# A change to a kernel

A Trainium2 kernel in raw Bass. Each change is traced through the code before it is run; then its result is given, and at the end why.

## The inputs

From the reference program:

~~~python
D_MODEL = 1024
BATCH = 1
SEQ = 256
DEPTH = 2
GRID_W = 64
CTX_LEN = 256
HEAD_DIM = 64
MIX_W = D_MODEL
Q_BLOCK = 128
ROPE_THETA = 10000.0
DIFF_HEADS = MIX_W // 2 // (2 * HEAD_DIM)
DIFF_QK = DIFF_HEADS * 2 * HEAD_DIM
DIFF_V = DIFF_HEADS * 2 * HEAD_DIM
GQA_HEADS = MIX_W // 2 // HEAD_DIM
GQA_KV_HEADS = max(1, GQA_HEADS // 4)
GQA_GROUP = GQA_HEADS // GQA_KV_HEADS
GQA_Q = GQA_HEADS * HEAD_DIM
GQA_KV_W = GQA_KV_HEADS * HEAD_DIM
AB_Q = DIFF_QK + GQA_Q
AB_KV = DIFF_QK + DIFF_V + 2 * GQA_KV_W
AB_OUT = DIFF_V + GQA_Q
WINDOW = 128
WIN_HEADS = MIX_W // 2 // HEAD_DIM
WIN_KV_HEADS = max(1, WIN_HEADS // 4)
WIN_GROUP = WIN_HEADS // WIN_KV_HEADS
WIN_Q = WIN_HEADS * HEAD_DIM
WIN_KV_W = WIN_KV_HEADS * HEAD_DIM
NA_HEADS = MIX_W // 2 // HEAD_DIM
NA_W = NA_HEADS * HEAD_DIM
NA_ROWS_MAX = 8
NA_COLS = 16
CD_Q = WIN_Q + NA_W
CD_KV = 2 * WIN_KV_W + 2 * NA_W
CD_OUT = WIN_Q + NA_W
N_GROUPS = 4
EXPERTS_PER_GROUP = 8
TOP_K_IN_GROUP = 2
MOE_BLOCK = 128
def setup_inputs(seed=0):
    out = dict(first_inputs(seed))
    for name, value in second_inputs(seed + 1).items():
        if name != "x":
            out[name + "_2"] = value
    return out
def setup_inputs(seed=0):
    import zlib
    import numpy as np
    out = dict(_drawn_inputs(seed))
    spreads = {}
    factors = {'mod_b': 5.454,
     'diff_lambda': 7.594,
     'diff_subln_g': 52.28,
     'gqa_qk_g': 63.425,
     'cd_w_out': 4.265,
     'win_sink': 40.815,
     'na_rpb': 51.881,
     'moe_b_group': 64.0,
     'moe_b_router': 54.472,
     'attn_sinks_2': 8.0}
    for name, (base, spread) in spreads.items():
        noise = np.random.default_rng([zlib.crc32(name.encode()), seed]).standard_normal(out[name].shape)
        drawn = base * np.exp(spread * noise) if base else spread * noise
        out[name] = jnp.asarray(drawn.astype(out[name].dtype))
    for name, factor in factors.items():
        out[name] = (out[name] * factor).astype(out[name].dtype)
    return out
~~~

## The kernel

This version passes the check below. Parts that the changes do not touch are left out, as marked.

~~~python
from contextlib import ExitStack
import numpy as np
import concourse.bass as bass
from concourse import mybir
ALU = mybir.AluOpType
ACT = mybir.ActivationFunctionType
AX = mybir.AxisListType
F32 = mybir.dt.float32
I32 = mybir.dt.int32
U32 = mybir.dt.uint32
P = 128
D = 1024
KC = D // P
TS = 256
HD = 64
DEPTH = 2
NE = 32
CAP = 64
FH = 512
RING = 6
NBLK = 48
FFN = 2816
FC = FFN // P
ALPHA = (2.0 * DEPTH) ** 0.25
SCALE = HD ** -0.5
# ... lines 26 to 29 left out
    parts, at = [], 0
# ... lines 31 to 66 left out
def program(nc, A, out):
    stack = ExitStack()
    with stack:
# ... lines 70 to 93 left out
        sinks = sb("sinks", [P, 24])
        convw = sb("convw", [P, DEPTH, 3, 4])
        bgr = sb("bgr", [P, 36])
        neglam = sb("neglam", [P, 4])
        small = sb("small", [P, 64])
# ... lines 99 to 104 left out
        PS = stack.enter_context(nc.psum_tensor("PS", [P, 8, 512], F32))
# ... lines 106 to 110 left out
        def CR(name, n):
            return C(name).rearrange("p (t k) -> p t k", t=n)
        ident = C("ident")
        def carve(at, *shape):
            n = int(np.prod(shape))
            v = W[:, at:at + n]
            names = "abcd"[:len(shape)]
            if len(shape) > 1:
                v = v.rearrange(f"p ({' '.join(names)}) -> p {' '.join(names)}",
                                **{names[i]: shape[i] for i in range(len(shape) - 1)})
            return v
        tiles = []
        def cols(name, w, n0, n=512):
            tiles.append((name, lambda r, n=n: r[:, 0:KC * n].rearrange("p (c n) -> p c n", c=KC),
                          w[:, n0:n0 + n].rearrange("(c p) n -> p c n", p=P)))
# ... lines 126 to 132 left out
        for l in range(DEPTH):
# ... lines 134 to 139 left out
            else:
                for n0, n in ((0, 512), (512, 512), (1024, 256), (1280, 512), (1792, 512)):
                    cols("in1", w_in, n0, n)
            cols(f"out{l}", w_o, 0)
            cols(f"out{l}", w_o, 512)
# ... lines 145 to 156 stand in the diff
            for j in range(6):
                n = min(512, FFN - 512 * j)
                cols(f"ffn_gate_{l}", A["w_ffn_gate_2"][l], 512 * j, n)
                cols(f"ffn_up_{l}", A["w_ffn_up_2"][l], 512 * j, n)
# ... lines 161 to 174 left out
        class Chain:
            def __init__(self, eng, name):
                self.eng, self.sem, self.n = eng, sem(name), 0
            def __call__(self, ins):
                self.n += 1
                ins.then_inc(self.sem, 1)
# ... lines 181 to 188 left out
        def end_stage(eng, name):
            stage_count[name] = stage_count.get(name, 0) + 1
            eng.drain().then_inc(sem("stage_ended"), 1)
            eng.wait_ge(sem("stage_ended"), 4 * stage_count[name])
# ... lines 193 to 207 left out
        def proj_list(l):
            L = []
            def feat(tile, m, dst, n, rms=None, rope=False):
                L.append(dict(tile=tile, kind="f", m=m, dst=dst, n=n, rms=rms, rope=rope))
            def toks(tile, c0, n, dst, nt=4):
                for t in range(nt):
                    L.append(dict(tile=tile, kind="t", c0=c0, n=n, tt=t, dst=dst[:, t, 0:n], rms=None, rope=False))
# ... lines 215 to 235 left out
        PROJ = [proj_list(0), proj_list(1)]
        qa2 = carve(0, 4, TS)
        qc2 = carve(1024, 4, TS)
        kc2 = carve(2048, 4, TS)
        kd2 = carve(3072, 2, TS)
        kraw2 = carve(3584, TS)
        va2 = carve(3840, 2, P)
        vc2 = carve(4096, 2, 512)
        bh2 = carve(5120, 4, TS)
        bb2 = carve(6144, 4, TS)
        bc2 = carve(7168, 4, TS)
# ... lines 247 to 272 stand in the diff
        def halves(k):
            return slice(HD * k, HD * k + HD)
        def units_of(stage):
            U = []
            if stage == "att0":
                for t in range(4):
# ... lines 279 to 285 left out
                    for hq in range(8):
                        i = hq % 2
                        kv = hq // 4
# ... lines 289 to 292 left out
            elif stage == "att1":
                for t in range(2):
                    for hq in range(8):
                        i, kv = hq % 2, hq // 4
                        U.append(dict(comps=[(q1T[halves(i), hq // 2, t * P:t * P + P], kT[halves(i), 4 + kv, :])],
                                      n=512, mask=(CR("near", 2)[:, t, :], TS, 1.0), sink=sinks[:, hq:hq + 1],
                                      diff=False, pb=HD * i, dv=HD,
                                      v=[VS[:, kc, kv * HD:kv * HD + HD] for kc in range(4)],
                                      out=o1T[halves(i), hq // 2, t * P:t * P + P]))
                    for hn in range(8):
                        i = hn % 2
                        U.append(dict(comps=[(q1T[halves(i), 4 + hn // 2, t * P:t * P + P], kT[halves(i), hn // 2, :])],
                                      n=512, mask=(rpbT[:, t, hn, :], TS, 1.0), sink=None,
# ... lines 306 to 338 stand in the diff
            return b[:, :, c, :] if T == 512 else b[:, 0, c, :]
        X = dict(xrow=carve(0, 4, D), xe=carve(4096, KC, CAP), hid=carve(4608, 512), sil=carve(5120, 512),
                 hidT=carve(5632, 4, CAP), ysb=carve(5888, 2, 512), sel=carve(6912, 4, CAP),
                 y1=carve(7680, 2, D), y2=carve(9728, 2, D), tz=carve(11776, 2, 512))
        rb = 12800
        R = {}
# ... lines 345 to 353 left out
        def proj_total(L):
            nr, np_ = sum(e["rms"] is not None for e in L), sum(e["rope"] for e in L)
            return dict(mm=len(L), evacuated=len(L), squared=nr, stat=nr, root=nr, normed=nr, rotated=np_, roped=np_)
        def att_total(s):
            u, j = len(UNITS[s]), len(comp_unit[s])
            return dict(scores=j, max=j, exp=j, probs=u, transposed=u, turned=u, pv=u, out=u)
# ... lines 360 to 373 stand in the diff
        def sig(tag, what):
            return sem(f"{family[tag]}_{what}")
        def at(tag, what, v):
            base = 0
            for t, totals in FAMILIES[family[tag]]:
                if t == tag:
                    return sig(tag, what), base + v
                base += totals[what]
        @block.tensor
        def _(pe):
            taken = [0]
            def take(name):
                seq = taken[0]
                assert tiles[seq][0] == name, (tiles[seq][0], name)
                assert len(used) == seq
                g, slot, n, _ = slot_of(seq)
                pe.wait_ge(loaded(g, slot), 16 * n)
                taken[0] += 1
                return tiles[seq][1](ring[:, slot, :])
            def release(s, v):
                used.append((s, v))
# ... lines 395 to 406 left out
            def project(tag, L, tile_name, x, wide):
                n_rms = n_rope = 0
                w, cur = None, -1
# ... lines 410 to 429 left out
                for g, e in enumerate(L):
                    if e["tile"] != cur:
                        w, cur = take(tile_name), e["tile"]
# ... lines 433 to 456 left out
            def attention(stage):
                U, cu = UNITS[stage], comp_unit[stage]
                for i in range(len(U) + 3):
# ... lines 460 to 477 left out
                    if 0 <= i - 3 < len(U):
                        v = i - 3
                        u = U[v]
                        pe.wait_ge(*at(stage, "turned", v + 1))
                        if v >= NO[stage]:
                            pe.wait_ge(*at(stage, "out", v - NO[stage] + 1))
# ... lines 484 to 487 left out
                        mm.then_inc(sig(stage, "pv"), 1)
# ... lines 489 to 498 left out
            def out_proj(tag, tile_name, T, x):
                for g in range(KC):
                    if g % 4 == 0:
                        w = take(tile_name)
                    for c in range(KC):
                        mm = pe.matmul(PS[:, g, 0:T], w[:, c, (g % 4) * P:(g % 4) * P + P], x[:, c, 0:T],
                                       start=(c == 0), stop=(c == KC - 1))
# ... lines 506 to 511 stand in the diff
                    if c == 0:
                        pe.wait_ge(*at(tag, "z", per_chunk(c + 7)))
                    o = PS[:, 0, 0:T].rearrange("p (s t) -> p s t", s=2) if T == 512 else PS[:, 0, 0:T]
                    mm = pe.matmul(o, C("mean_d"), hv(T, c), start=(c == 0), stop=(c == KC - 1))
                mm.then_inc(sig(tag, "mean"), 1)
                for c in range(KC):
# ... lines 518 to 520 left out
                    mm.then_inc(sig(tag, "var"), 1)
# ... lines 522 to 618 left out
            project("proj1", PROJ[1], "in1", a, True)
            attention("att1")
            out_proj("mix1", "out1", TS, o1T)
# ... lines 622 to 651 stand in the diff
                g = 0
                for j in range(6):
                    nm = min(4, FC - 4 * j)
                    for part, nm_ in ((0, f"ffn_gate_{l}"), (1, f"ffn_up_{l}")):
                        w = take(nm_)
                        for m in range(nm):
# ... lines 658 to 660 left out
                            if j and part == 1:
                                pe.wait_ge(*at(tag, "hid", k - 3))
                            for c in range(KC):
                                mm = pe.matmul(PS[:, 4 * part + m, 0:TS], w[:, c, m * P:m * P + P], h[:, 0, c, :],
                                               start=(c == 0), stop=(c == KC - 1))
# ... lines 666 to 677 stand in the diff
                    release(sem(f"down_{l}"), j + 1)
                norm(f"down_{l}", TS, lambda c: KC)
            assert taken[0] == len(tiles)
        @block.scalar
        def _(act):
# ... lines 683 to 690 left out
            act.dma_start(small[:, 0:16], A["cT"]).then_inc(sem("c_loaded"), 16)
# ... lines 692 to 701 left out
            act.activation(neglam[:, 1:3], neglam[:, 1:3], ACT.Exp).then_inc(sem("lam_exp"), 1)
            end_stage(act, "act")
            def project(tag, L, dup, rpb=False):
# ... lines 705 to 744 left out
            def attention(stage):
                U, cu = UNITS[stage], comp_unit[stage]
                B = att_bufs(ATT)
                for i in range(len(U) + 3):
                    if i < len(U):
                        u = U[i]
                        for j in range(u["j0"], u["j1"]):
                            act.wait_ge(*at(stage, "max", j + 1))
                            if j >= 4:
                                act.wait_ge(*at(stage, "transposed", cu[j - 4] + 1))
                            src = B["Sm"][:, j % 2, 0:u["n"]] if u["mask"] else PS[:, j % 4, 0:u["n"]]
                            if u["sink"] is not None:
                                act.activation(small[:, 24 + j % 8:25 + j % 8], u["sink"], ACT.Exp,
                                               bias=small[:, 8 + j % 8:9 + j % 8])
                            act.activation(B["Pm"][:, j % 4, 0:u["n"]], src, ACT.Exp, bias=small[:, 8 + j % 8:9 + j % 8],
                                           scale=SCALE, accum_out=small[:, 16 + j % 8:17 + j % 8])\
                               .then_inc(sig(stage, "exp"), 1)
                    if 0 <= i - 2 < len(U):
                        v = i - 2
                        act.wait_ge(*at(stage, "transposed", v + 1))
                        if v >= 2:
                            act.wait_ge(*at(stage, "pv", v - 1))
                        act.activation(B["PT"][:, v % 2, 0:U[v]["n"]], PS[:, 4 + v % 2, 0:U[v]["n"]], ACT.Copy)\
                           .then_inc(sig(stage, "turned"), 1)
                    if 0 <= i - 3 < len(U):
                        v = i - 3
                        u = U[v]
                        act.wait_ge(*at(stage, "pv", v + 1))
# ... lines 773 to 778 stand in the diff
                for m in range(4):
                    act.wait_ge(sem("subln_stat"), m + 1)
                    act.activation(carve(2048 + m * 512, 512), PS[:, m, :], ACT.Sqrt, bias=C("eps_rms"))\
                       .then_inc(sem("subln_root"), 1)
                end_stage(act, "act")
            def gated(tag, l, T):
                for g in range(KC):
# ... lines 786 to 788 left out
                    for s in range(T // TS):
                        ins = act.activation(carve(13824 + (g % 2) * 512 + s * TS, TS), PS[:, g, s * TS:s * TS + TS],
                                             ACT.Copy, scale=mods[:, l, 2 * KC + g, s:s + 1])
                    ins.then_inc(sig(tag, "gated"), 1)
            def norm(tag, T, gain, bias, extra=None):
                for c in range(KC):
# ... lines 795 to 800 left out
                    act.activation(o, hv(T, c), ACT.Square).then_inc(sig(tag, "squared"), 1)
# ... lines 802 to 809 left out
            def moe(l):
# ... lines 811 to 832 left out
                with engine_loop(act, 0, pairs) as i:
                    for s in range(2):
# ... lines 835 to 837 left out
                        with engine_loop(act, 0, n) as k:
# ... lines 839 to 850 left out
                            act.activation(X["ysb"][:, s, :], PS[:, 6 + s, :], ACT.Copy).then_inc(sem(f"y_copied{l}"), 1)
                            act.wait_ge(sem(f"y_copied{l}"), j2)
                            act.sem_inc(sem("act_step"), 1)
                            for h2 in range(2):
                                act.dma_start(Yd[bass.ds(b0 * CAP + k * CAP, CAP), h2 * 512:h2 * 512 + 512],
                                              X["ysb"][h2 * CAP:h2 * CAP + CAP, s, :]).then_inc(sem(f"y_stored{l}_{s}"), 16)
                for s in range(2):
                    total = act.value_load(sub_i[0:1, 4, 2 + s:3 + s], min_val=2, max_val=NBLK + 1)
                    act.wait_ge(sem(f"y_stored{l}_{s}"), total * 32)
# ... lines 860 to 869 left out
            project("proj1", PROJ[1], (kraw, kT[:, 4:6, :], 512), rpb=True)
            attention("att1")
            gated("mix1", 1, TS)
# ... lines 873 to 888 stand in the diff
                    j, m = divmod(k, 4)
                    act.wait_ge(*at(tag, "mm", 8 * j + m + 1))
# ... lines 891 to 897 stand in the diff
        @block.vector
        def _(dve):
            link = Chain(dve, "dve_link")
            dve.wait_ge(sem("params"), 16 * 15)
            lv = carve(0, 4, HD)
            link(dve.tensor_tensor(carve(256, 2, HD), lv[:, 0:4:2, :], lv[:, 1:4:2, :], ALU.mult))
            dve.tensor_reduce(neglam[:, 1:3], carve(256, 2, HD), AX.X, ALU.add).then_inc(sem("lam_dot"), 1)
# ... lines 905 to 924 left out
            def project(tag, L):
                n_rms = n_rope = 0
                for g, e in enumerate(L):
                    if e["rms"] is not None:
                        dve.wait_ge(*at(tag, "root", n_rms + 1))
                        link(dve.reciprocal(rs_b[:, n_rms % 2, :], rs_b[:, n_rms % 2, :]))
                        dve.scalar_tensor_tensor(out=e["dst"], in0=e["dst"], scalar=qkg[:, e["rms"]:e["rms"] + 1],
                                                 in1=rs_b[:, n_rms % 2, :], op0=ALU.mult, op1=ALU.mult)\
                           .then_inc(sig(tag, "normed"), 1)
                        n_rms += 1
                    if e["rope"]:
                        d = e["dst"][:, 0:TS]
                        b = rp_b[:, n_rope % 2, :]
                        dve.wait_ge(*at(tag, "rotated", n_rope + 1))
                        dve.tensor_tensor(b, PS[:, 6 + n_rope % 2, 0:TS], C("sin"), ALU.mult)
                        link(dve.tensor_tensor(d, d, C("cos"), ALU.mult))
                        dve.tensor_tensor(d, d, b, ALU.add).then_inc(sig(tag, "roped"), 1)
                        n_rope += 1
            def attention(stage):
                U = UNITS[stage]
                B = att_bufs(ATT)
                S8 = lambda base, j: small[:, base + j % 8:base + j % 8 + 1]
                for i in range(len(U) + 1):
# ... lines 948 to 963 left out
                    if i >= 1:
                        pu = U[i - 1]
                        for j in range(pu["j0"], pu["j1"]):
                            dve.wait_ge(*at(stage, "exp", j + 1))
# ... lines 968 to 970 left out
                    if i < len(U):
                        link.wait(got_max)
                        for j in range(u["j0"], u["j1"]):
                            if u["sink"] is not None:
                                link(dve.tensor_scalar(S8(0, j), S8(0, j), SCALE, u["sink"], ALU.mult, ALU.max))
                                dve.tensor_scalar(S8(8, j), S8(0, j), -1.0, None, ALU.mult).then_inc(sig(stage, "max"), 1)
                            else:
                                dve.tensor_scalar(S8(8, j), S8(0, j), -SCALE, None, ALU.mult).then_inc(sig(stage, "max"), 1)
                    if i >= 1:
# ... lines 980 to 982 left out
                        if not pu["diff"]:
                            dve.tensor_scalar(p, p, S8(32, j), None, ALU.mult).then_inc(sig(stage, "probs"), 1)
                        else:
# ... lines 986 to 988 left out
                            dve.scalar_tensor_tensor(out=p, in0=B["Pm"][:, (j + 1) % 4, 0:n], scalar=S8(40, j + 1), in1=p,
                                                     op0=ALU.mult, op1=ALU.add).then_inc(sig(stage, "probs"), 1)
# ... lines 991 to 996 stand in the diff
                    r = carve(2048 + m * 512, 512)
                    link(dve.reciprocal(r, r))
# ... lines 999 to 1002 left out
            def residual(tag, T, gated):
                for g in range(KC):
# ... lines 1005 to 1012 left out
                    dve.scalar_tensor_tensor(out=hv(T, g), in0=hv(T, g), scalar=ALPHA, in1=o, op0=ALU.mult, op1=ALU.add)\
                       .then_inc(sig(tag, "z"), 1)
            def norm(tag, T):
# ... lines 1016 to 1019 left out
                for c in range(KC):
                    dve.tensor_tensor(hv(T, c), hv(T, c), o, ALU.subtract).then_inc(sig(tag, "centred"), 1)
# ... lines 1022 to 1028 left out
            def moe(l):
                T = 512 if l == 0 else TS
                nt = T // P
                L, f, A3 = R["L"][:, 0:nt], R["f"], R["A"]
# ... lines 1033 to 1154 left out
                for tt in range(nt):
                    ins = place_second(tt)
                ins.then_inc(sem(f"selected{l}"), 1)
                pairs = dve.value_load(np_i[0:1, 0:1], min_val=1, max_val=NE // 2)
                with engine_loop(dve, 0, pairs) as i:
                    for s in range(2):
                        n = dve.value_load(sub_i[0:1, 0, bass.ds(i * 2 + s, 1)], min_val=1, max_val=8)
                        b0 = dve.value_load(sub_i[0:1, 1, bass.ds(i * 2 + s, 1)], min_val=0, max_val=NBLK - 1)
                        with engine_loop(dve, 0, n) as k:
# ... lines 1164 to 1171 left out
                            for tt in range(nt):
                                ins = place_first(0, tt)
# ... lines 1174 to 1176 left out
                            for tt in range(nt):
                                ins = place_second(tt)
# ... lines 1179 to 1181 left out
                            dve.tensor_tensor(X["hid"][0:CAP, :], X["sil"][CAP:P, :], PS[CAP:P, 3, :], ALU.mult)\
# ... lines 1183 to 1188 left out
                for tt in range(nt):
# ... lines 1190 to 1194 left out
                    for hf in range(2):
# ... lines 1196 to 1203 left out
                        dve.scalar_tensor_tensor(out=hh, in0=hh, scalar=ALPHA, in1=tz, op0=ALU.mult, op1=ALU.add)\
                           .then_inc(sig(f"moe{l}", "z"), 1)
# ... lines 1206 to 1223 left out
            end_stage(dve, "dve")
            attention("att1")
            residual("mix1", TS, True)
            norm("mix1", TS)
            modulate(1, 3, TS, "mix1")
# ... lines 1229 to 1259 stand in the diff
                tag = f"ffn_{l}"
                for k in range(FC):
                    j, m = divmod(k, 4)
                    nm = min(4, FC - 4 * j)
# ... lines 1264 to 1270 stand in the diff
                                             op0=ALU.mult, op1=ALU.add).then_inc(sig(f"down_{l}", "z"), 1)
                norm(f"down_{l}", TS)
                end_stage(dve, "dve")
        @block.gpsimd
        def _(pool):
            link = Chain(pool, "pool_link")
            def idle(n):
                for _ in range(n):
                    end_stage(pool, "pool")
# ... lines 1280 to 1299 left out
            pool.memset(carve(0, 2 * D), 0.0).then_inc(sem("zero_rows"), 1)
            pool.wait_ge(sem("zero_rows"), 1)
            for b in range(NBLK * CAP // 256):
                pool.dma_start(Yd[b * 256:b * 256 + 256, :].rearrange("(p r) n -> p (r n)", p=P), carve(0, 2 * D))\
                    .then_inc(sem("blocks_zeroed"), 16)
            pool.wait_ge(sem("blocks_zeroed"), 16 * (NBLK * CAP // 256))
            idle(1)
# ... lines 1307 to 1313 stand in the diff
                g, slot, n, k = slot_of(seq)
                name, view, src = tiles[seq]
                sp.dma_start(view(ring[:, slot, :]), src).then_inc(loaded(g, slot), 16)
            def expert(l, s, e, r0):
                for k, w in enumerate(("moe_w1", "moe_w3", "moe_w2")):
# ... lines 1319 to 1393 left out
~~~

## The check

Each version is built for the chip and then run in the instruction-level simulator with its race detector on. The run must end, and the outputs must be finite and agree with the reference within bounds. A version can fail by a data race, a semaphore race, a deadlock, NaN or inf, wrong values, a read of memory that it has not written, or a refusal by the build. The simulator fills memory that was never written with NaN and refuses most reads of bytes that still belong to an earlier tile.

## Change 1, to the kernel above

~~~diff
--- before.py
+++ after.py
@@ -145,12 +145,12 @@
             seg_start.append(len(tiles))
         for l in range(DEPTH):
             w = A["w_in_2"][l]
-            for n0, n in ((0, 512), (512, 256), (768, 512), (1280, 512), (1792, 512),
-                          (2304, 512), (2816, 512), (3328, 512)):
-                cols(f"in2_{l}", w, n0, n)
-            for b, br in enumerate("abc"):
-                cols(f"gate2_{l}", w, 3840 + D * b)
-                cols(f"gate2_{l}", w, 3840 + D * b + 512)
+            for n0, n in ((0, 512), (512, 256), (2304, 512), (2816, 512), (3328, 512),
+                          (768, 512), (1280, 512), (1792, 512)):
+                cols(f"front_{l}", w, n0, n)
+            for j in range(6):
+                cols(f"front_{l}", w, 3840 + 512 * j)
+            for br in "abc":
                 rows(f"branch2_{l}", A[f"w_branch_{br}_2"][l], 0)
             cols(f"out2_{l}", A["w_out_2"][l], 0)
             cols(f"out2_{l}", A["w_out_2"][l], 512)
@@ -247,26 +247,63 @@
         cv2 = carve(8192, 4, TS)
         ya2 = carve(9216, 4, TS)
         yc2 = carve(10240, 4, TS)
-        G2 = carve(0, 8, TS)
-        M2 = carve(2048, 8, TS)
-        mt2 = carve(11776, 2, TS)
+        G2 = [a[:, 0], a[:, 1], h[:, 1]]
+        M2 = carve(0, 8, TS)
+        mt2 = carve(11264, 2, TS)
         hid2 = carve(0, FC, TS)
         sg2 = carve(6144, 4, TS)
-        def proj2_list():
+        def front_list():
             L = []
-            for t0, dst in ((0, qa2),):
-                for m in range(4):
-                    L.append(dict(tile=t0, kind="f", m=m, dst=dst[:, m, :], n=TS, rms=None, rope=False))
-            L.append(dict(tile=1, kind="f", m=0, dst=kraw2, n=TS, rms=None, rope=False))
-            for t in range(2):
-                L.append(dict(tile=1, kind="t", c0=P, n=P, tt=t, dst=va2[:, t, :], rms=None, rope=False))
-            for t0, dst in ((2, bh2), (3, bb2), (4, bc2), (5, qc2), (6, kc2)):
-                for m in range(4):
-                    L.append(dict(tile=t0, kind="f", m=m, dst=dst[:, m, :], n=TS, rms=None, rope=False))
-            for t in range(2):
-                L.append(dict(tile=7, kind="t", c0=0, n=512, tt=t, dst=vc2[:, t, :], rms=None, rope=False))
+            def feat(tile, dst, count=4):
+                for m in range(count):
+                    L.append(dict(tile=tile, kind="f", c0=m * P, dst=dst[:, m, :]))
+            def toks(tile, c0, n, dst):
+                for t in range(2):
+                    L.append(dict(tile=tile, kind="t", c0=c0, n=n, tt=t, dst=dst[:, t, :]))
+            feat(0, qa2)
+            L.append(dict(tile=1, kind="f", c0=0, dst=kraw2))
+            toks(1, P, P, va2)
+            feat(2, qc2)
+            feat(3, kc2)
+            toks(4, 0, 512, vc2)
+            feat(5, bh2)
+            feat(6, bb2)
+            feat(7, bc2)
+            for j in range(6):
+                feat(8 + j, G2[j // 2][:, 4 * (j % 2):4 * (j % 2) + 4, :])
             return L
-        PROJ2 = proj2_list()
+        FRONT = front_list()
+        LEAD = 7
+        SLOTS = len(FRONT) - LEAD
+        S_PS, T_PS, V_PS, D_PS = (0, 1), (2, 3), (4, 5), (6, 7)
+        Sm2 = carve(11776, 2, 2, TS)
+        PT2 = carve(12800, 2, 512)
+        def pairs_of(l):
+            U = []
+            slope = [2.0 ** (-8.0 * (i + 1.0) / 16) for i in range(16)]
+            for kind in "ac":
+                for t in range(2):
+                    n = P * (t + 1)
+                    for m in range(4):
+                        U.append(dict(
+                            t=t, m=m, n=n, sink=kind == "a",
+                            q=[(qa2 if kind == "a" else qc2)[HD * i:HD * i + HD, m, t * P:t * P + P] for i in range(2)],
+                            k=[kd2[HD * i:HD * i + HD, m // 2, 0:n] if kind == "a" else kc2[HD * i:HD * i + HD, m, 0:n]
+                               for i in range(2)],
+                            mask=CR("swa" if kind == "a" else "causal", 2)[:, t, 0:n],
+                            slope=[slope[(0 if kind == "a" else 8) + 2 * m + i] / SCALE for i in range(2)],
+                            v=[[va2[:, kc, m // 2 * HD:m // 2 * HD + HD] if kind == "a"
+                                else vc2[:, kc, (2 * m + i) * HD:(2 * m + i) * HD + HD] for kc in range(n // P)]
+                               for i in range(2)],
+                            sinks=sinks[:, 8 + 8 * l + 2 * m:10 + 8 * l + 2 * m],
+                            out=(ya2 if kind == "a" else yc2)[:, m, t * P:t * P + P]))
+            return U
+        PAIRS = [pairs_of(l) for l in range(DEPTH)]
+        NP_ = len(PAIRS[0])
+        score_at = {(5 * u) // 2: u for u in range(NP_)}
+        turn_at = {d + 2: u for d, u in score_at.items()}
+        value_at = {d + 4: u for d, u in score_at.items()}
+        assert max(value_at) < SLOTS
         ATT = TMP
         def att_bufs(at):
             return dict(Sm=carve(at, 2, 512), Pm=carve(at + 1024, 4, 512)[:, :, :], PT=carve(at + 3072, 2, 512))
@@ -306,33 +343,14 @@
                                       diff=False, pb=HD * i, dv=HD,
                                       v=[V[:, kc, hn * HD:hn * HD + HD] for kc in range(4)],
                                       out=o1T[halves(i), 4 + hn // 2, t * P:t * P + P]))
-            else:
-                l = int(stage[-1])
-                slope = [2.0 ** (-8.0 * (i + 1.0) / 16) for i in range(16)]
-                for t in range(2):
-                    n = P * (t + 1)
-                    for hq in range(8):
-                        i, kv = hq % 2, hq // 4
-                        U.append(dict(comps=[(qa2[halves(i), hq // 2, t * P:t * P + P], kd2[halves(i), kv, 0:n])],
-                                      n=n, mask=(CR("swa", 2)[:, t, 0:n], n, slope[hq] / SCALE),
-                                      sink=sinks[:, 8 + 8 * l + hq:9 + 8 * l + hq], diff=False, pb=HD * i, dv=HD,
-                                      v=[va2[:, kc, kv * HD:kv * HD + HD] for kc in range(n // P)],
-                                      out=ya2[halves(i), hq // 2, t * P:t * P + P]))
-                    for hc in range(8):
-                        i = hc % 2
-                        U.append(dict(comps=[(qc2[halves(i), hc // 2, t * P:t * P + P], kc2[halves(i), hc // 2, 0:n])],
-                                      n=n, mask=(CR("causal", 2)[:, t, 0:n], n, slope[8 + hc] / SCALE),
-                                      sink=None, diff=False, pb=HD * i, dv=HD,
-                                      v=[vc2[:, kc, hc * HD:hc * HD + HD] for kc in range(n // P)],
-                                      out=yc2[halves(i), hc // 2, t * P:t * P + P]))
             j = 0
             for u in U:
                 u["j0"] = j
                 j += len(u["comps"])
                 u["j1"] = j
             return U
-        UNITS = {s: units_of(s) for s in ("att0", "att1", "att2_0", "att2_1")}
-        NO = dict(att0=1, att1=2, att2_0=2, att2_1=2)
+        UNITS = {s: units_of(s) for s in ("att0", "att1")}
+        NO = dict(att0=1, att1=2)
         comp_unit = {s: [u for u, x in enumerate(UNITS[s]) for _ in x["comps"]] for s in UNITS}
         def hv(T, c, buf=None):
             b = h if buf is None else buf
@@ -360,14 +378,16 @@
         NORM = dict(mean=1, squared=KC, var=KC, std=1, centred=KC, scaled=KC, normed=KC)
         MIX = dict(NORM, mm=KC, gated=KC, z=KC)
         FAMILIES = {
-            "projection": [("proj0", proj_total(PROJ[0])), ("proj1", proj_total(PROJ[1])),
-                           ("proj2_0", proj_total(PROJ2)), ("proj2_1", proj_total(PROJ2))],
-            "attention": [(s, att_total(s)) for s in ("att0", "att1", "att2_0", "att2_1")],
+            "projection": [("proj0", proj_total(PROJ[0])), ("proj1", proj_total(PROJ[1]))],
+            "attention": [(s, att_total(s)) for s in ("att0", "att1")],
+            "front": [(f"front_{l}", dict(mm=len(FRONT), evacuated=len(FRONT), doubled=1, scores=NP_, shifted=NP_, masked=NP_,
+                                          exp=NP_, probs=NP_, turned=NP_, weights=NP_, pv=NP_, out=NP_, convolved=4))
+                      for l in range(DEPTH)],
             "norm": [("mix0", MIX), ("moe0", dict(NORM, mm=0, gated=0, z=8)), ("mix1", MIX),
                      ("moe1", dict(NORM, mm=0, gated=0, z=4)),
                      ("mix2_0", dict(MIX, gated=0)), ("down_0", dict(NORM, mm=0, gated=0, z=KC)),
                      ("mix2_1", dict(MIX, gated=0)), ("down_1", dict(NORM, mm=0, gated=0, z=KC))],
-            "branch": [(f"branch_{l}", dict(mm=48, gates=24, merged=24)) for l in range(DEPTH)],
+            "branch": [(f"branch_{l}", dict(mm=24, gates=3, merged=24)) for l in range(DEPTH)],
             "ffn": [(f"ffn_{l}", dict(mm=2 * FC, silu=FC, hid=FC)) for l in range(DEPTH)],
         }
         family = {tag: f for f, L in FAMILIES.items() for tag, _ in L}
@@ -506,6 +526,66 @@
                     mm.then_inc(sig(tag, "mm"), 1)
                     if g % 4 == 3:
                         release(*at(tag, "mm", g + 1))
+            def front(l):
+                tag, U = f"front_{l}", PAIRS[l]
+                w, cur = None, -1
+                def dense(g):
+                    nonlocal w, cur
+                    e = FRONT[g]
+                    if e["tile"] != cur:
+                        w, cur = take(tag), e["tile"]
+                    if g >= 2:
+                        pe.wait_ge(*at(tag, "evacuated", g - 1))
+                    for c in range(KC):
+                        if e["kind"] == "f":
+                            mm = pe.matmul(PS[:, D_PS[g % 2], 0:TS], w[:, c, e["c0"]:e["c0"] + P], h[:, 0, c, :],
+                                           start=(c == 0), stop=(c == KC - 1))
+                        else:
+                            mm = pe.matmul(PS[:, D_PS[g % 2], 0:e["n"]], h[:, 0, c, e["tt"] * P:e["tt"] * P + P],
+                                           w[:, c, e["c0"]:e["c0"] + e["n"]], start=(c == 0), stop=(c == KC - 1))
+                    mm.then_inc(sig(tag, "mm"), 1)
+                    if g + 1 == len(FRONT) or FRONT[g + 1]["tile"] != cur:
+                        release(*at(tag, "mm", g + 1))
+                for g in range(LEAD):
+                    dense(g)
+                for d in range(SLOTS):
+                    dense(LEAD + d)
+                    if d in score_at:
+                        v = score_at[d]
+                        u = U[v]
+                        if v == 0:
+                            pe.wait_ge(*at(tag, "doubled", 1))
+                        if v == 8:
+                            pe.wait_ge(*at(tag, "evacuated", LEAD + 10))
+                        if v:
+                            pe.wait_ge(*at(tag, "shifted", v))
+                        for i in range(2):
+                            mm = pe.matmul(PS[:, S_PS[i], 0:u["n"]], u["q"][i], u["k"][i], start=True, stop=True)
+                        mm.then_inc(sig(tag, "scores"), 1)
+                    if d in turn_at:
+                        v = turn_at[d]
+                        n = U[v]["n"]
+                        pe.wait_ge(*at(tag, "probs", v + 1))
+                        if v >= 2:
+                            pe.wait_ge(*at(tag, "weights", v - 1))
+                        for i in range(2):
+                            for kc in range(n // P):
+                                mm = pe.transpose(PS[:, T_PS[v % 2], i * n + kc * P:i * n + kc * P + P],
+                                                  Sm2[:, v % 2, i, kc * P:kc * P + P], ident)
+                        mm.then_inc(sig(tag, "turned"), 1)
+                    if d in value_at:
+                        v = value_at[d]
+                        u = U[v]
+                        n = u["n"]
+                        pe.wait_ge(*at(tag, "weights", v + 1))
+                        if v >= 2:
+                            pe.wait_ge(*at(tag, "out", v - 1))
+                        for kc in range(n // P):
+                            for i in range(2):
+                                mm = pe.matmul(PS[HD * i:HD * i + HD, V_PS[v % 2], 0:P], u["v"][i][kc],
+                                               PT2[:, v % 2, i * n + kc * P:i * n + kc * P + P],
+                                               start=(kc == 0), stop=(kc == n // P - 1), skip_group_check=True)
+                        mm.then_inc(sig(tag, "pv"), 1)
             def norm(tag, T, per_chunk):
                 for c in range(KC):
                     pe.wait_ge(*at(tag, "z", per_chunk(c)))
@@ -622,30 +702,26 @@
             norm("mix1", TS, lambda c: KC)
             moe(1)
             for l in range(DEPTH):
-                project(f"proj2_{l}", PROJ2, f"in2_{l}", h, False)
-                attention(f"att2_{l}")
+                front(l)
                 tag = f"branch_{l}"
                 for b, y in enumerate((ya2, cv2, yc2)):
-                    for part in range(2):
-                        for m in range(KC):
-                            if part == 0 and m % 4 == 0:
-                                w = take(f"gate2_{l}")
-                            if part == 1 and m == 0:
-                                w = take(f"branch2_{l}")
-                            g = (2 * b + part) * KC + m
-                            if part == 0 and b:
-                                pe.wait_ge(*at(tag, "merged", (b - 1) * KC + m + 1))
-                            if part == 1:
-                                pe.wait_ge(*at(tag, "gates", b * KC + m + 1))
-                            n = KC if part == 0 else 4
-                            for c in range(n):
-                                lhs = w[:, c, (m % 4) * P:(m % 4) * P + P] if part == 0 else w[:, c, m * P:m * P + P]
-                                rhs = h[:, 0, c, :] if part == 0 else y[:, c, :]
-                                mm = pe.matmul(PS[:, m, 0:TS], lhs, rhs, start=(c == 0), stop=(c == n - 1))
-                            mm.then_inc(sig(tag, "mm"), 1)
-                            if (part == 0 and m % 4 == 3) or (part == 1 and m == 7):
-                                release(*at(tag, "mm", g + 1))
-                end_stage(pe, "pe")
+                    if b == 1:
+                        pe.wait_ge(*at(f"front_{l}", "convolved", 4))
+                    w = take(f"branch2_{l}")
+                    for m in range(KC):
+                        if b:
+                            pe.wait_ge(*at(tag, "merged", (b - 1) * KC + m + 1))
+                        elif m in T_PS:
+                            pe.wait_ge(*at(f"front_{l}", "weights", NP_))
+                        elif m in V_PS:
+                            pe.wait_ge(*at(f"front_{l}", "out", NP_))
+                        elif m in D_PS:
+                            pe.wait_ge(*at(f"front_{l}", "evacuated", len(FRONT)))
+                        for c in range(4):
+                            mm = pe.matmul(PS[:, m, 0:TS], w[:, c, m * P:m * P + P], y[:, c, :], start=(c == 0), stop=(c == 3))
+                        mm.then_inc(sig(tag, "mm"), 1)
+                    release(*at(tag, "mm", b * KC + KC))
+                pe.wait_ge(*at(tag, "merged", 3 * KC))
                 out_proj(f"mix2_{l}", f"out2_{l}", TS, M2)
                 norm(f"mix2_{l}", TS, lambda c: KC)
                 tag = f"ffn_{l}"
@@ -666,12 +742,15 @@
                             mm.then_inc(sig(tag, "mm"), 1)
                             g += 1
                         release(*at(tag, "mm", g))
-                end_stage(pe, "pe")
                 for j in range(6):
                     nk = min(4, FC - 4 * j)
                     w = take(f"ffn_down_{l}")
                     for c in range(nk):
-                        for m in range(KC):
+                        if j == 0 and c == 0:
+                            pe.wait_ge(*at(tag, "hid", FC - 2))
+                        for m in (2, 3, 6, 7, 0, 1, 4, 5):
+                            if j == 0 and c == 0 and m == 0:
+                                pe.wait_ge(*at(tag, "hid", FC))
                             mm = pe.matmul(PS[:, m, 0:TS], w[:, c, m * P:m * P + P], hid2[:, 4 * j + c, :],
                                            start=(j == 0 and c == 0), stop=(4 * j + c == FC - 1))
                     mm.then_inc(sem(f"down_{l}"), 1)
@@ -773,6 +852,47 @@
                         act.activation(u["out"], PS[u["pb"]:u["pb"] + u["dv"], 6 + v % NO[stage], 0:P], ACT.Copy)\
                            .then_inc(sig(stage, "out"), 1)
                 end_stage(act, "act")
+            def front(l):
+                tag, U = f"front_{l}", PAIRS[l]
+                def evacuate(g):
+                    e = FRONT[g]
+                    act.wait_ge(*at(tag, "mm", g + 1))
+                    n = TS if e["kind"] == "f" else e["n"]
+                    act.activation(e["dst"], PS[:, D_PS[g % 2], 0:n], ACT.Copy).then_inc(sig(tag, "evacuated"), 1)
+                for g in range(LEAD):
+                    evacuate(g)
+                    if g == 4:
+                        act.wait_ge(*at(tag, "evacuated", 5))
+                        for kv in range(2):
+                            for i in range(2):
+                                ins = act.activation(kd2[halves(i), kv, :], kraw2[halves(kv), :], ACT.Copy)
+                        ins.then_inc(sig(tag, "doubled"), 1)
+                for d in range(SLOTS):
+                    evacuate(LEAD + d)
+                    if d in turn_at:
+                        v = turn_at[d]
+                        n = U[v]["n"]
+                        act.wait_ge(*at(tag, "turned", v + 1))
+                        if v >= 2:
+                            act.wait_ge(*at(tag, "pv", v - 1))
+                        act.activation(PT2[:, v % 2, 0:2 * n], PS[:, T_PS[v % 2], 0:2 * n], ACT.Copy)\
+                           .then_inc(sig(tag, "weights"), 1)
+                    if d in value_at:
+                        v = value_at[d]
+                        act.wait_ge(*at(tag, "pv", v + 1))
+                        act.activation(U[v]["out"], PS[:, V_PS[v % 2], 0:P], ACT.Copy).then_inc(sig(tag, "out"), 1)
+                    if d in score_at:
+                        v = score_at[d]
+                        u, b = U[v], 2 * (v % 2)
+                        n = u["n"]
+                        act.wait_ge(*at(tag, "masked", v + 1))
+                        if u["sink"]:
+                            act.activation(small[:, 24 + b:26 + b], small[:, 24 + b:26 + b], ACT.Exp)
+                        for i in range(2):
+                            p = Sm2[:, v % 2, i, 0:n]
+                            ins = act.activation(p, p, ACT.Exp, bias=small[:, 8 + b + i:9 + b + i], scale=SCALE,
+                                                 accum_out=small[:, 16 + b + i:17 + b + i])
+                        ins.then_inc(sig(tag, "exp"), 1)
             def subln():
                 for m in range(4):
                     act.activation(carve(m * 512, 512), oT[:, m, :], ACT.Square).then_inc(sem("subln_squared"), 1)
@@ -873,16 +993,11 @@
             norm("mix1", TS, lng[:, 2, :], lnb[:, 2, :])
             moe(1)
             for l in range(DEPTH):
-                project(f"proj2_{l}", PROJ2, (kraw2, kd2, TS))
-                attention(f"att2_{l}")
+                front(l)
                 tag = f"branch_{l}"
+                act.wait_ge(*at(f"front_{l}", "evacuated", len(FRONT)))
                 for b in range(3):
-                    for m in range(KC):
-                        act.wait_ge(*at(tag, "mm", 2 * b * KC + m + 1))
-                        if b:
-                            act.wait_ge(*at(tag, "merged", (b - 1) * KC + m + 1))
-                        act.activation(G2[:, m, :], PS[:, m, 0:TS], ACT.Sigmoid).then_inc(sig(tag, "gates"), 1)
-                end_stage(act, "act")
+                    act.activation(G2[b], G2[b], ACT.Sigmoid).then_inc(sig(tag, "gates"), 1)
                 norm(f"mix2_{l}", TS, lng2[:, 2 * l, :], lnb2[:, 2 * l, :])
                 tag = f"ffn_{l}"
                 for k in range(FC):
@@ -891,7 +1006,6 @@
                     if k >= 4:
                         act.wait_ge(*at(tag, "hid", k - 3))
                     act.activation(sg2[:, m, :], PS[:, m, 0:TS], ACT.Silu).then_inc(sig(tag, "silu"), 1)
-                end_stage(act, "act")
                 norm(f"down_{l}", TS, lng2[:, 2 * l + 1, :], lnb2[:, 2 * l + 1, :])
             act.dma_start(out, h[:, 0]).then_inc(sem("out_stored"), 16)
             act.wait_ge(sem("out_stored"), 16)
@@ -991,6 +1105,55 @@
                 if stage == "att0":
                     take_mods(1)
                 end_stage(dve, "dve")
+            def front(l):
+                tag, U = f"front_{l}", PAIRS[l]
+                def finish(v):
+                    u, b = U[v], 2 * (v % 2)
+                    dve.wait_ge(*at(tag, "exp", v + 1))
+                    total, inverse = small[:, 16 + b:18 + b], small[:, 32 + b:34 + b]
+                    if u["sink"]:
+                        link(dve.tensor_tensor(total, total, small[:, 24 + b:26 + b], ALU.add))
+                    link(dve.reciprocal(inverse, total))
+                    for i in range(2):
+                        p = Sm2[:, v % 2, i, 0:u["n"]]
+                        ins = dve.tensor_scalar(p, p, inverse[:, i:i + 1], None, ALU.mult)
+                    ins.then_inc(sig(tag, "probs"), 1)
+                for d in range(SLOTS + 1):
+                    if d in score_at:
+                        v = score_at[d]
+                        u, b = U[v], 2 * (v % 2)
+                        n = u["n"]
+                        dve.wait_ge(*at(tag, "scores", v + 1))
+                        if v >= 2:
+                            dve.wait_ge(*at(tag, "turned", v - 1))
+                        for i in range(2):
+                            ins = dve.scalar_tensor_tensor(out=Sm2[:, v % 2, i, 0:n], in0=u["mask"], scalar=u["slope"][i],
+                                                           in1=PS[:, S_PS[i], 0:n], op0=ALU.mult, op1=ALU.add)
+                        ins.then_inc(sig(tag, "shifted"), 1)
+                        dve.wait_ge(*at(tag, "shifted", v + 1))
+                        top, low = small[:, b:b + 2], small[:, 8 + b:10 + b]
+                        link(dve.tensor_reduce(top, Sm2[:, v % 2, :, 0:n], AX.X, ALU.max))
+                        if u["sink"]:
+                            link(dve.scalar_tensor_tensor(out=top, in0=top, scalar=SCALE, in1=u["sinks"],
+                                                          op0=ALU.mult, op1=ALU.max))
+                            dve.tensor_tensor(small[:, 24 + b:26 + b], u["sinks"], top, ALU.subtract)
+                            dve.tensor_scalar(low, top, -1.0, None, ALU.mult).then_inc(sig(tag, "masked"), 1)
+                        else:
+                            dve.tensor_scalar(low, top, -SCALE, None, ALU.mult).then_inc(sig(tag, "masked"), 1)
+                    if d - 1 in score_at:
+                        finish(score_at[d - 1])
+                    if 24 <= d < 28:
+                        m = d - 24
+                        if m == 0:
+                            dve.wait_ge(*at(tag, "evacuated", LEAD + 22))
+                        x, o = bc2[:, m, :], cv2[:, m, :]
+                        link(dve.tensor_tensor(x, x, bh2[:, m, :], ALU.mult))
+                        link(dve.tensor_scalar(o, x, convw[:, l, 2, m:m + 1], None, ALU.mult))
+                        link(dve.scalar_tensor_tensor(out=o[:, 1:TS], in0=x[:, 0:TS - 1], scalar=convw[:, l, 1, m:m + 1],
+                                                      in1=o[:, 1:TS], op0=ALU.mult, op1=ALU.add))
+                        link(dve.scalar_tensor_tensor(out=o[:, 2:TS], in0=x[:, 0:TS - 2], scalar=convw[:, l, 0, m:m + 1],
+                                                      in1=o[:, 2:TS], op0=ALU.mult, op1=ALU.add))
+                        dve.tensor_tensor(o, o, bb2[:, m, :], ALU.mult).then_inc(sig(tag, "convolved"), 1)
             def subln():
                 for m in range(4):
                     dve.wait_ge(sem("subln_root"), m + 1)
@@ -1229,31 +1392,19 @@
             end_stage(dve, "dve")
             moe(1)
             for l in range(DEPTH):
-                dve.wait_ge(*at(f"proj2_{l}", "evacuated", 19))
-                link(dve.tensor_tensor(bc2, bc2, bh2, ALU.mult))
-                for m in range(4):
-                    u, o = bc2[:, m, :], cv2[:, m, :]
-                    link(dve.tensor_scalar(o, u, convw[:, l, 2, m:m + 1], None, ALU.mult))
-                    link(dve.scalar_tensor_tensor(out=o[:, 1:TS], in0=u[:, 0:TS - 1], scalar=convw[:, l, 1, m:m + 1],
-                                                  in1=o[:, 1:TS], op0=ALU.mult, op1=ALU.add))
-                    link(dve.scalar_tensor_tensor(out=o[:, 2:TS], in0=u[:, 0:TS - 2], scalar=convw[:, l, 0, m:m + 1],
-                                                  in1=o[:, 2:TS], op0=ALU.mult, op1=ALU.add))
-                dve.tensor_tensor(cv2, cv2, bb2, ALU.mult)
-                end_stage(dve, "dve")
-                attention(f"att2_{l}")
+                front(l)
                 tag = f"branch_{l}"
                 for b in range(3):
+                    dve.wait_ge(*at(tag, "gates", b + 1))
                     for m in range(KC):
-                        dve.wait_ge(*at(tag, "gates", b * KC + m + 1))
-                        dve.wait_ge(*at(tag, "mm", (2 * b + 1) * KC + m + 1))
+                        dve.wait_ge(*at(tag, "mm", b * KC + m + 1))
                         if b == 0:
-                            dve.tensor_tensor(M2[:, m, :], G2[:, m, :], PS[:, m, 0:TS], ALU.mult)\
+                            dve.tensor_tensor(M2[:, m, :], G2[b][:, m, :], PS[:, m, 0:TS], ALU.mult)\
                                .then_inc(sig(tag, "merged"), 1)
                         else:
-                            link(dve.tensor_tensor(mt2[:, m % 2, :], G2[:, m, :], PS[:, m, 0:TS], ALU.mult))
+                            link(dve.tensor_tensor(mt2[:, m % 2, :], G2[b][:, m, :], PS[:, m, 0:TS], ALU.mult))
                             dve.tensor_tensor(M2[:, m, :], M2[:, m, :], mt2[:, m % 2, :], ALU.add)\
                                .then_inc(sig(tag, "merged"), 1)
-                end_stage(dve, "dve")
                 residual(f"mix2_{l}", TS, False)
                 norm(f"mix2_{l}", TS)
                 end_stage(dve, "dve")
@@ -1264,7 +1415,6 @@
                     dve.wait_ge(*at(tag, "silu", k + 1))
                     dve.wait_ge(*at(tag, "mm", 8 * j + nm + m + 1))
                     dve.tensor_tensor(hid2[:, k, :], sg2[:, m, :], PS[:, 4 + m, 0:TS], ALU.mult).then_inc(sig(tag, "hid"), 1)
-                end_stage(dve, "dve")
                 dve.wait_ge(sem(f"down_{l}"), 6)
                 for g in range(KC):
                     dve.scalar_tensor_tensor(out=h[:, 0, g, :], in0=h[:, 0, g, :], scalar=ALPHA, in1=PS[:, g, 0:TS],
@@ -1307,7 +1457,7 @@
             moe(0)
             idle(3)
             moe(1)
-            idle(2 * 6)
+            idle(2 * 2)
         @block.sync
         def _(sp):
             def load(seq):
~~~

### Trace

1. The hunks in order.
- Tiles: `front_{l}` takes 14 column tiles (order 0, 512, 2304, 2816, 3328, 768, 1280, 1792, then six gate tiles); three `branch2` row tiles follow.
- Buffers: G2 moves to `a[:, 0], a[:, 1], h[:, 1]`, M2 to W 0, and mt2 to 11264. Sm2 (11776) and PT2 (12800) are new, as are FRONT, PAIRS and the slot tables.
- `units_of`, UNITS and NO lose att2. FAMILIES gains `front` and changes `branch`.
- PE gets `front(l)`, branch products without gate products, and a `merged` wait before `out_proj`. It loses the branch and ffn stage ends, and the down products get `hid` waits and a new bank order.
- ACT gets `front`, whole-buffer Sigmoids, and fewer stage ends.
- DVE gets `front` with the convolution inside and fewer stage ends. Pool idles 2*2 instead of 2*6.

2. Weight order. FRONT has qa2 g0-3, kraw2 g4, va2 g5-6, qc2 g7-10, kc2 g11-14, vc2 g15-16, bh2 g17-20, bb2 g21-24, bc2 g25-28 and gates g29-52. That is 53 groups, so SLOTS is 46. Tile 2 now comes from column 2304, which was qc2's old tile 5. Tiles 3 and 4 are 2816 and 3328, and tiles 5-7 are 768, 1280 and 1792. Each matches its destination. Gate tile j starts at 3840+512j and lands in `G2[j // 2]`, chunks `4 * (j % 2)` onward, as the old D*b spacing did. `dense` releases before the next `take`, so `len(used) == seq` holds; the branch loop releases once per tile.

3. Space in W. kd2 3072-3584, kraw2 to 3840, va2 to 4096, vc2 to 5120, bh2, bb2 and bc2 to 8192, cv2 to 9216, ya2 to 10240, yc2 to 11264, mt2 to 11776, Sm2 to 12800, PT2 to 13824. None overlap, and `gated` already reaches 14848. M2 0-2048 covers qa2 and qc2. DVE writes it only after a branch `mm`, which PE issues after the last scores, and MATMULs complete in program order by the Trainium skill's page on TensorE. Closed.

4. Does the slot schedule deadlock? Scores fall at d = 0,2,5,7,10,...,35,37, turns at +2, values at +4 (last 41 < 46).
- d=0: PE runs g7 after evacuated 6, waits `doubled` (ACT raises it after g4), and does scores 0. DVE shifts, reduces and raises masked 1. ACT runs exp 0 after evacuating g7.
- d=1: PE g8 needs evacuated 7, met in the lead. DVE finish(0) raises probs 1.
- d=2: PE g9 needs evacuated 8 (g7, slot 0). Scores 1 needs shifted 1, and turn 0 needs probs 1; DVE runs finish(0) before score 1. ACT copies weights 1 before exp 1.
- d=4: value 0 needs weights 1.
- d=20: v=8 waits evacuated 17, covering g0-16, so qc2, kc2 and vc2 are complete; PE's g27 already needed 26.
- d=41: value 15 needs weights 16 from ACT slot 39 and out 14.
Each wait points to an earlier slot or earlier place in the slot. DVE's score v waits turned v-1, given at s(v-2)+2, before s(v). No cycle.

5. Are Sm2, PT2 and `small` reused too early? Sm2[v%2] is rewritten after `turned` v-1, so unit v-2 has been transposed. PT2 is rewritten after `pv` v-1. Columns of `small` are 0-3, 8-11, 16-19, 24-27 and 32-35, in pairs by parity. DVE's finish(v) waits exp v+1 and comes before any score v+1, since slots differ by at least 2; thus ACT has read unit v's bias before v+2 overwrites it. ACT's accumulation for v+2 follows masked v+3, after DVE read the totals. Same-engine reads of fresh results go through `link` or the `shifted` wait. `link`'s wait sits in left-out lines; the unlinked pair (column 24, then `low`) leans on the strict FIFO queue, and its reader is ACT after `masked`. ACT's small Exp is read by DVE after the later `exp`, the same form as the sink Exp in the printed attention.

6. PSUM banks. Scores for i=0 and 1 use row halves 0-63 and 64-127 but banks 0 and 1, so the row-tile collision warning is met. Is the pv pair in one bank safe? Outputs are partitions 0-63 and 64-127, separate quadrants, with K=128, so they are column tiles; `start` at kc=0 clears only its own quadrants. Interleaving is therefore sound. Transposes fill up to 512 fp32, exactly one bank. S banks are rewritten after `shifted` v, T after `weights`, V after `out`, D after evacuated g-1. DVE touches only S, and ACT only T, V and D.

7. Arithmetic. Head 2m+i has kv = m//2, matching hq//4. Slopes and sinks index 2m+i. With a sink, top = max(SCALE*top, sink), low = -top, and column 24 = sink - top, then exp; without one, low = -SCALE*top. The reduce input [P,2,n] along X gives [P,2]. Operands are legal: the shift takes one SBUF and one PSUM tensor. Outputs land on partitions 64i of chunk m, as before.

8. Convolution. At d=24 the wait is evacuated 29, i.e. g0-28, all of bh2, bb2 and bc2. ACT reaches that in slot 21, without any DVE work later than unit 8 (slot 20). Steps are linked and the per-chunk formula equals the old one. Four increments match `convolved=4`, and PE waits for 4 before cv2.

9. Branch. For b=0 banks 2,3 wait weights 16, 4,5 wait out 16, and 6,7 wait evacuated 53. Banks 0,1 have no wait: is the last shift still reading them? PE waited probs 16 for turn 15, which follows shift 16 on DVE. Closed. ya2 at m=0: value 15 waited out 14, beyond the eight ya2 units. yc2 is read at b=2, after out 16. Gates: ACT waits evacuated 53, then Sigmoids in place; DVE waits gates b+1. Totals mm=24, gates=3, merged=24 match the loops.

10. G2's home. `h[:, 1]` is unused for 256 tokens, since `hv` takes `b[:, 0, c, :]` and dense reads `h[:, 0]`. The allocation of `a` is left out; its use as wide projection input and `hv`'s buffer form agree with [P,2,KC,TS]. The norm's scratch is also left out, but the centred pass awaits PE's mean, issued after every merge.

11. Removed stage ends. Earlier there were six per layer (project, attention, branch, mix norm, ffn, down norm). Two are left, with Pool's `idle(2 * 2)` and DVE's two printed ends; PE and ACT end inside their norms, whose tails are left out but did so by the old count of six. `out_proj` overwrites banks and reads M2 after merged 24. Down: k=20,21 use banks 0,1,4,5; banks 2,3,6,7 are free after hid 20, and 0,1,4,5 are written after hid 22. hid2 chunk 0 exists by then, and each bank starts once at j=0,c=0. ACT's silu reads precede `hid`. Closed.

12. Weighing. No printed line yields a fault. The riskiest new access is the first branch product in banks 0 and 1 while DVE might still read scores; `pe.wait_ge(*at(tag, "probs", v + 1))` at v=15 closes it. Remaining doubt lies in left-out lines: `a`'s allocation, norm scratch and the semaphore total. The forecast is a pass.

Verdict before the run: it passes the check (chance of passing: 86 in 100).

### Result

The version passed the check. It also gave the right result on a Trainium2 chip.

## Why change 1 passed

A near version failed with a data race:

~~~text
RaceCondition: Single-core race (core 0)
READ(h) without proper synchronization with prior op WRITE(h) which is Activation instruction #850, but this READ is only synchronized with Activation instructions through #849.
Prior Instruction I-8282 : ACT Activation wait:S[front_mm]>=52 out=[dt.float32@h_set+3584:[[4096, 128], [1, 256]]] in=[dt.float32@PS_set+3584:[[4096, 128], [1, 256]], 0, 1, 0] func=ActivationFunctionType.Copy  update:S[front_evacuated]++1
Current Instruction I-8287 : ACT Activation out=[dt.float32@h_set+2048:[[4096, 128], [1, 2048]]] in=[dt.float32@h_set+2048:[[4096, 128], [1, 2048]], 0, 1, 0] func=ActivationFunctionType.Sigmoid  update:S[branch_gates]++1
~~~

From that version to this one:

~~~diff
--- before.py
+++ after.py
@@ -996,4 +996,5 @@
                 front(l)
                 tag = f"branch_{l}"
+                act.wait_ge(*at(f"front_{l}", "evacuated", len(FRONT)))
                 for b in range(3):
                     act.activation(G2[b], G2[b], ACT.Sigmoid).then_inc(sig(tag, "gates"), 1)
~~~

The easiest place to break is the hand-over from evacuation to gating, both on ACT. Group 51 (gate tile 5, third chunk) is copied to h+3584 (2048 + 6 x 256). The third Sigmoid then reads and overwrites `G2[2]`, which is h+2048 for 2048 elements.

ACT's own waits do not cover that copy. `mm` 53 is raised after PE passed `pe.wait_ge(*at(tag, "evacuated", g - 1))` with g = 52. That proves evacuated 51, groups 0 to 50, and leaves the copies of groups 51 and 52 open.

The near version's message names exactly this: the prior Copy, waiting for front_mm>=52, is Activation #850, and the Sigmoid is synchronised only through #849. The only differing line, `act.wait_ge(*at(f"front_{l}", "evacuated", len(FRONT)))`, waits for all 53 copies before the first Sigmoid.

The rule comes from the message: program order on ACT does not order a read after a write; a wait or an explicit drain does. The Trainium skill's VectorE page supports it, reporting a ScalarE accumulator output read stale as the next op's `scale` when no semaphore stands between. Whether this pair would go stale on a chip is not run. The passing version also gave the right result on a chip.

The trace in hindsight. The forecast was right. Step 9 decided it with "ACT waits evacuated 53, then Sigmoids in place", but did not say that this is a same-engine hazard or that ACT's other waits prove only 51 copies. Step 12 ranked banks 0 and 1 as the riskiest access instead; that access is closed as the step says. Steps 5, 10 and 11 rested on left-out lines: `link`'s wait, the allocation of `a`, the norm scratch and the norms' stage ends. The pass settles these for the simulator's check, and the chip result agrees.

To carry over. When a stage end is removed and an engine then works in place on a buffer it has just filled, count which of its own writes a semaphore wait proves complete; a producer's double-buffer wait can leave the last two uncovered.
